# Expert weights move from two buffers to three, with the third in the shared arena, and the weight and table prefetch waits are rewritten

A Trainium2 kernel in raw Bass, reviewed for correctness before it was run.

## The reference

~~~python
import jax, jax.numpy as jnp
from jax import lax
import numpy as np
D_MODEL = 1024
BATCH = 1
SEQ = 2048
DEPTH = 2
CHUNK = 64
D_MIX = D_MODEL
HEAD_DIM = 64
ATT_WIDTH = D_MIX // 2
ATT_HEADS = ATT_WIDTH // HEAD_DIM
ATT_KV_HEADS = ATT_HEADS // 4
ATT_GROUP = ATT_HEADS // ATT_KV_HEADS
KV_WIDTH = ATT_KV_HEADS * HEAD_DIM
WINDOW = 128
WINDOW_CHUNKS = WINDOW // CHUNK
POOL_WIDTH = D_MIX // 4
POOL_WINDOWS = (2, 4, 8, 16)
POOL_GROUPS = len(POOL_WINDOWS)
POOL_GROUP_DIM = POOL_WIDTH // POOL_GROUPS
RET_WIDTH = D_MIX // 4
RET_HEADS = RET_WIDTH // HEAD_DIM
ROPE_BASE = 10000.0
IN_SIZES = (ATT_WIDTH, KV_WIDTH, KV_WIDTH, POOL_WIDTH, RET_WIDTH, RET_WIDTH, RET_WIDTH, RET_WIDTH)
D_IN = sum(IN_SIZES)
IN_SPLITS = [int(s) for s in np.cumsum(IN_SIZES)[:-1]]
N_EXPERTS = 32
N_EXPERT_GROUPS = 8
EXPERTS_PER_GROUP = N_EXPERTS // N_EXPERT_GROUPS
TOP_K = 2
D_EXPERT = D_MODEL // 2
EPS = 1e-6
kernel_name = "hybrid_swa_pool_retention_grouped_moe"
def rms_norm(x, g=None):
    xf = x.astype(jnp.float32)
    y = xf * lax.rsqrt(jnp.mean(xf * xf, axis=-1, keepdims=True) + EPS)
    if g is not None:
        y = y * g.astype(jnp.float32)
    return y.astype(x.dtype)
def rope(x, pos):
    half = x.shape[-1] // 2
    freq = 1.0 / (ROPE_BASE ** (jnp.arange(half, dtype=jnp.float32) / half))
    ang = pos[:, None] * freq[None, :]
    cos = jnp.cos(ang)[None, :, None, :]
    sin = jnp.sin(ang)[None, :, None, :]
    x1, x2 = x[..., :half], x[..., half:]
    return jnp.concatenate([x1 * cos - x2 * sin, x1 * sin + x2 * cos], axis=-1)
def _chunk_context(t):
    nc = t.shape[1]
    parts = []
    for j in range(WINDOW_CHUNKS - 1, -1, -1):
        if j == 0:
            parts.append(t)
        else:
            pad = [(0, 0), (j, 0)] + [(0, 0)] * (t.ndim - 2)
            parts.append(jnp.pad(t, pad)[:, :nc])
    return jnp.concatenate(parts, axis=2)
def sliding_window_sink_attention(q, k, v, q_gain, k_gain, sinks):
    b, s, _ = q.shape
    nc = s // CHUNK
    q = rms_norm(q.reshape(b, s, ATT_HEADS, HEAD_DIM), q_gain)
    k = rms_norm(k.reshape(b, s, ATT_KV_HEADS, HEAD_DIM), k_gain)
    v = v.reshape(b, s, ATT_KV_HEADS, HEAD_DIM)
    qb = q.reshape(b, nc, CHUNK, ATT_KV_HEADS, ATT_GROUP, HEAD_DIM)
    kb = _chunk_context(k.reshape(b, nc, CHUNK, ATT_KV_HEADS, HEAD_DIM))
    vb = _chunk_context(v.reshape(b, nc, CHUNK, ATT_KV_HEADS, HEAD_DIM))
    sc = jnp.einsum('bnqhgd,bnkhd->bnhgqk', qb, kb).astype(jnp.float32) * (HEAD_DIM ** -0.5)
    key_shift = WINDOW_CHUNKS - 1 - jnp.arange(WINDOW_CHUNKS * CHUNK) // CHUNK
    valid = jnp.arange(nc)[:, None] >= key_shift[None, :]
    sc = jnp.where(valid[None, :, None, None, None, :], sc, jnp.finfo(jnp.float32).min)
    sink = jnp.broadcast_to(sinks.astype(jnp.float32).reshape(1, 1, ATT_KV_HEADS, ATT_GROUP, 1, 1),
                            sc.shape[:-1] + (1,))
    p = jax.nn.softmax(jnp.concatenate([sc, sink], axis=-1), axis=-1)[..., :-1]
    o = jnp.einsum('bnhgqk,bnkhd->bnqhgd', p.astype(vb.dtype), vb)
    return o.reshape(b, s, ATT_WIDTH)
def multiscale_pool(u, pool_w, pool_scale):
    b, s, _ = u.shape
    uf = u.astype(jnp.float32)
    cs = jnp.cumsum(uf, axis=1)
    t1 = jnp.arange(1, s + 1, dtype=jnp.float32)[None, :, None]
    outs = []
    for gi, w in enumerate(POOL_WINDOWS):
        sl = slice(gi * POOL_GROUP_DIM, (gi + 1) * POOL_GROUP_DIM)
        c = cs[..., sl]
        shifted = jnp.pad(c, ((0, 0), (w, 0), (0, 0)))[:, :s]
        mean = (c - shifted) / jnp.minimum(t1, float(w))
        outs.append(mean - uf[..., sl])
    d = jnp.stack(outs, axis=2)
    y = jnp.einsum('bsgc,gce->bsge', d, pool_w.astype(jnp.float32)).reshape(b, s, POOL_WIDTH)
    return (y * pool_scale.astype(jnp.float32)).astype(u.dtype)
def retention(q, k, v, g, pos):
    b, s, _ = q.shape
    nc = s // CHUNK
    q = rope(q.astype(jnp.float32).reshape(b, s, RET_HEADS, HEAD_DIM), pos)
    k = rope(k.astype(jnp.float32).reshape(b, s, RET_HEADS, HEAD_DIM), pos) * (HEAD_DIM ** -0.5)
    v = v.astype(jnp.float32).reshape(b, s, RET_HEADS, HEAD_DIM)
    gamma = 1.0 - jnp.power(2.0, -5.0 - jnp.arange(RET_HEADS, dtype=jnp.float32))
    idx = jnp.arange(CHUNK, dtype=jnp.float32)
    diff = idx[:, None] - idx[None, :]
    dmask = jnp.where(diff >= 0, gamma[:, None, None] ** jnp.maximum(diff, 0.0), 0.0)
    qc = q.reshape(b, nc, CHUNK, RET_HEADS, HEAD_DIM)
    kc = k.reshape(b, nc, CHUNK, RET_HEADS, HEAD_DIM)
    vc = v.reshape(b, nc, CHUNK, RET_HEADS, HEAD_DIM)
    inner = jnp.einsum('bnqhd,bnkhd->bnhqk', qc, kc) * dmask
    inner = jnp.einsum('bnhqk,bnkhe->bnqhe', inner, vc)
    zeta = gamma[:, None] ** (CHUNK - 1.0 - idx)[None, :]
    xi = gamma[:, None] ** (idx + 1.0)[None, :]
    kv = jnp.einsum('bnkhd,hk,bnkhe->bnhde', kc, zeta, vc)
    decay = (gamma ** CHUNK)[None, :, None, None]
    def step(state, kv_n):
        return decay * state + kv_n, state
    _, r_prev = lax.scan(step, jnp.zeros((b, RET_HEADS, HEAD_DIM, HEAD_DIM), jnp.float32),
                         jnp.moveaxis(kv, 1, 0))
    r_prev = jnp.moveaxis(r_prev, 0, 1)
    cross = jnp.einsum('bnqhd,hq,bnhde->bnqhe', qc, xi, r_prev)
    y = rms_norm(inner + cross).reshape(b, s, RET_WIDTH)
    return (jax.nn.silu(g.astype(jnp.float32)) * y).astype(g.dtype)
def moe_ffn(h, router_w, router_b, w_gate, w_up, w_down):
    b, s, d = h.shape
    t = b * s
    hf = h.reshape(t, d)
    scores = jax.nn.sigmoid(jnp.dot(hf.astype(jnp.float32), router_w.astype(jnp.float32)))
    biased = (scores + router_b.astype(jnp.float32)).reshape(t, N_EXPERT_GROUPS, EXPERTS_PER_GROUP)
    group_score = lax.top_k(biased, 2)[0].sum(-1)
    _, g_idx = lax.top_k(group_score, 1)
    in_group = jnp.take_along_axis(biased, g_idx[:, :, None], axis=1)[:, 0]
    _, local = lax.top_k(in_group, TOP_K)
    e_idx = g_idx * EXPERTS_PER_GROUP + local
    gate_w = jnp.take_along_axis(scores, e_idx, axis=1)
    gate_w = gate_w / jnp.sum(gate_w, axis=-1, keepdims=True)
    flat_e = e_idx.reshape(-1)
    order = jnp.argsort(flat_e)
    tok = order // TOP_K
    sizes = jnp.bincount(flat_e, length=N_EXPERTS).astype(jnp.int32)
    xs = hf[tok]
    a = lax.ragged_dot(xs, w_gate, sizes)
    u = lax.ragged_dot(xs, w_up, sizes)
    ys = lax.ragged_dot(jax.nn.silu(a) * u, w_down, sizes)
    y = jnp.zeros_like(ys).at[order].set(ys).reshape(t, TOP_K, d)
    out = jnp.einsum('tkd,tk->td', y, gate_w.astype(y.dtype))
    return out.reshape(b, s, d)
def setup_inputs(seed: int = 0) -> dict:
    key = jax.random.key(seed)
    ks = jax.random.split(key, 16)
    f32 = jnp.float32
    n = lambda k, shape, sc: jax.random.normal(k, shape, f32) * sc
    return {
        "x": n(ks[0], (BATCH, SEQ, D_MODEL), 1.0),
        "norm_mix": 1.0 + n(ks[1], (DEPTH, D_MODEL), 0.1),
        "w_in": n(ks[2], (DEPTH, D_MODEL, D_IN), D_MODEL ** -0.5),
        "q_norm": 1.0 + n(ks[3], (DEPTH, HEAD_DIM), 0.1),
        "k_norm": 1.0 + n(ks[4], (DEPTH, HEAD_DIM), 0.1),
        "sinks": n(ks[5], (DEPTH, ATT_HEADS), 0.5),
        "pool_w": n(ks[6], (DEPTH, POOL_GROUPS, POOL_GROUP_DIM, POOL_GROUP_DIM), POOL_GROUP_DIM ** -0.5),
        "pool_scale": 1.0 + n(ks[7], (DEPTH, POOL_WIDTH), 0.1),
        "w_out": n(ks[8], (DEPTH, D_MIX, D_MODEL), 0.5 * D_MIX ** -0.5),
        "norm_ffn": 1.0 + n(ks[9], (DEPTH, D_MODEL), 0.1),
        "router_w": n(ks[10], (D_MODEL, N_EXPERTS), D_MODEL ** -0.5),
        "router_b": n(ks[11], (N_EXPERTS,), 0.01),
        "w_gate": n(ks[12], (DEPTH, N_EXPERTS, D_MODEL, D_EXPERT), D_MODEL ** -0.5),
        "w_up": n(ks[13], (DEPTH, N_EXPERTS, D_MODEL, D_EXPERT), D_MODEL ** -0.5),
        "w_down": n(ks[14], (DEPTH, N_EXPERTS, D_EXPERT, D_MODEL), 0.5 * D_EXPERT ** -0.5),
    }
def reference(x, norm_mix, w_in, q_norm, k_norm, sinks, pool_w, pool_scale, w_out,
              norm_ffn, router_w, router_b, w_gate, w_up, w_down):
    pos = jnp.arange(x.shape[1], dtype=jnp.float32)
    for l in range(DEPTH):
        h = rms_norm(x, norm_mix[l])
        proj = jnp.einsum('bsd,de->bse', h, w_in[l])
        q_a, k_a, v_a, u_b, q_c, k_c, v_c, g_c = jnp.split(proj, IN_SPLITS, axis=-1)
        y_a = sliding_window_sink_attention(q_a, k_a, v_a, q_norm[l], k_norm[l], sinks[l])
        y_b = multiscale_pool(u_b, pool_w[l], pool_scale[l])
        y_c = retention(q_c, k_c, v_c, g_c, pos)
        mix = jnp.concatenate([y_a, y_b, y_c], axis=-1)
        x = x + jnp.einsum('bse,ed->bsd', mix, w_out[l])
        x = x + moe_ffn(rms_norm(x, norm_ffn[l]), router_w, router_b, w_gate[l], w_up[l], w_down[l])
    return x
_drawn_inputs = setup_inputs
def setup_inputs(seed=0):
    import zlib
    import numpy as np
    out = dict(_drawn_inputs(seed))
    spreads = {}
    factors = {'sinks': 6.636}
    for name, (base, spread) in spreads.items():
        noise = np.random.default_rng([zlib.crc32(name.encode()), seed]).standard_normal(out[name].shape)
        drawn = base * np.exp(spread * noise) if base else spread * noise
        out[name] = __import__('jax').numpy.asarray(drawn.astype(out[name].dtype))
    for name, factor in factors.items():
        out[name] = (out[name] * factor).astype(out[name].dtype)
    return out
~~~

## The kernel before

This version passed the check below.

Parts that the change does not touch are left out, as marked.

~~~python
from contextlib import ExitStack
import numpy as np
import concourse.bass as bass
from concourse import mybir
P = 128
SEQ, D, DEPTH = 2048, 1024, 2
TILES = SEQ // P
DC = D // P
DIN = 2048
HD = 64
QW, KVW, UW, RW = 512, 128, 256, 256
Q0, K0, V0 = 0, QW, QW + KVW
U0 = V0 + KVW
RQ0 = U0 + UW
RV0, RG0 = RQ0 + 2 * RW, RQ0 + 3 * RW
NE, DE = 32, 512
FC = DE // P
NT = 168
WIDTHS = (NT,) * 6 + (160,) * 2 + (155,) * 2 + (150,) * 3 + (140,) * 3 + (135,) * 8 + (P,) * 8
GROUPS = tuple(-(-w // 32) for w in WIDTHS)
TURN_GROUPS = sum(GROUPS)
LANE_GROUPS = tuple(sum(GROUPS[b::2]) for b in range(2))
GMAX = max(GROUPS)
PIECE = D // 4
ROUNDS = -(-SEQ // NT)
STRIDE = ROUNDS * NT
PADS = 512
EPS = 1e-6
BIG = 1e30
FIRST = 4096
ARENA = 25016
WINDOWS = (2, 4, 8, 16)
# ... lines 33 to 35 left out
ALU = mybir.AluOpType
ACT = mybir.ActivationFunctionType
X = mybir.AxisListType.X
CONSTS = {}
# ... lines 40 to 46 left out
NCONST = _at
def constant_arrays():
# ... lines 49 to 71 left out
    put("rev8", np.tile(8 - np.arange(8), (P, 1)))
    put("rev32", np.tile(32 - np.arange(32), (P, 1)))
    put("slot0", np.tile(STRIDE * np.arange(NE), (P, 1)))
    put("thr", np.tile(np.arange(ROUNDS), (P, 1)))
    put("keys", np.tile(32 - np.arange(32) + FIRST * 32 * (np.arange(32) == 0), (P, 1)))
    put("place32", np.tile(np.arange(32), (P, 1)))
    put("per_width", np.tile(1.0 / np.array(WIDTHS), (P, 1)))
    put("offset", np.tile((1.015 + FIRST * (np.arange(32) == 0)) / np.array(WIDTHS), (P, 1)))
    put("token", i)
    put("quarter", np.tile(i // 32, (1, GMAX)))
# ... lines 82 to 86 left out
    rot = np.stack([np.cos(ang), np.sin(ang)], 1)[:, :, None, :] * scale[:, None, :, None]
    pads = np.zeros((NE * STRIDE, 2), np.int32)
    pads[:, 0] = 4 * (SEQ + np.arange(NE * STRIDE) % (PADS // 2))
    return {"consts": c.astype(np.float32), "rot": rot.reshape(SEQ, 512).astype(np.float32),
            "pads": pads}
def by_quarters(a, axis):
    n = a.ndim - axis - 1
    a = a.reshape(a.shape[:axis] + (4, DC, 32) + a.shape[axis + 1:])
    return a.swapaxes(axis + 1, axis + 2).reshape(a.shape[:axis] + (D,) + a.shape[a.ndim - n:])
def by_chunks(a):
    return a.reshape(a.shape[:-1] + (4, DC, 32)).swapaxes(-3, -2).reshape(a.shape)
def small_parameters(norm_mix, norm_ffn, q_norm, k_norm, sinks, pool_w, pool_scale, router_w, router_b):
    both = lambda a: np.concatenate([a, a], 1)[:, :, None]
# ... lines 100 to 105 left out
    maps = maps.reshape(DEPTH, P, 2 * P)
    router = np.broadcast_to(router_w.reshape(DC, P, NE).transpose(1, 0, 2).reshape(1, P, DC * NE), (DEPTH, P, DC * NE))
    bias = np.broadcast_to(router_b.reshape(1, 1, NE), (DEPTH, P, NE))
    return np.ascontiguousarray(np.concatenate(
        [per_chunk(norm_mix), per_chunk(norm_ffn), both(q_norm), both(k_norm), heads, maps,
         per_chunk(pool_scale), router, bias, by_quarters(norm_ffn, 1).reshape(DEPTH, P, DC)], 2))
def program(nc, x, small, w_in, w_out, w_gate, w_up, w_down, consts_d, rot_d, pads_d, out):
    hrows = nc.dram_tensor("hrows", (SEQ + PADS, D), F32).ap()
    table = nc.dram_tensor("table", (NE * STRIDE, 2), I32).ap()
    hpieces, opieces = (t.rearrange("t (a c) -> (t a) c", a=4) for t in (hrows, out))
    with ExitStack() as ctx:
        def sb(name, cols, dt=F32):
            return ctx.enter_context(nc.sbuf_tensor(name, [P, cols], dt))
        def sem(name):
            return ctx.enter_context(nc.semaphore(name))
        bank = [ctx.enter_context(nc.psum_tensor(f"bank{i}", [P, 512], F32)) for i in range(8)]
        bA, bB, bC, bD, bE, bF, bIP0, bIP1 = bank
        bIP = [bIP0, bIP1]
        cst = sb("cst", NCONST)
        def const(name, p0=0, p1=P):
            at, n = CONSTS[name]
            return cst[p0:p1, at:at + n]
        ident, before, ones, causal = (const(n) for n in ("ident", "before", "ones", "causal"))
        pool_cur = const("pool_cur").rearrange("p (g n) -> p g n", g=4)
        pool_first = const("pool_first").rearrange("p (g n) -> p g n", g=4)
        pool_prev = const("pool_prev").rearrange("p (g n) -> p g n", g=4)
        wts = sb("wts", 24576)
        win = wts[:, 0:16384].rearrange("p (n d c) -> p n d c", n=4, d=DC)
        wout = wts[:, 16384:24576].rearrange("p (d c) -> p d c", d=DC)
        wexp = wts[:, :].rearrange("p (b g n) -> p b g n", b=2, g=3)
        par = sb("par", 2 * DC + 2 + 8 + 256 + 2 + 256 + 32 + DC)
        gmix, gffn = par[:, 0:8], par[:, 8:16]
        qg, kg, sink = par[:, 16:17], par[:, 17:18], par[:, 18:26]
        pw = par[:, 26:282].rearrange("p (j e) -> p j e", j=2)
        pscale = par[:, 282:284]
        rw = par[:, 284:540].rearrange("p (d e) -> p d e", d=DC)
        rb = par[:, 540:572]
        gffn8 = par[:, 572:580]
        qgs = sb("qgs", 1)
        base = sb("base", 32)
        rounds = sb("rounds", 1, I32)
        tab = sb("tab", NE * GMAX * 2, I32)[:, :].rearrange("p (i g c) -> p i g c", i=NE, g=GMAX)
        quarter = sb("quarter", GMAX, I32)
        order = sb("order", 32, I32)
        stat = sb("stat", 64)
        newton = sb("newton", 48)
        tok = sb("tok", 2)
        arena = sb("arena", ARENA)
        used = {"mix": 0, "moe": 0}
        def part(phase, n):
            at = used[phase]
            used[phase] = at + n
            assert used[phase] <= ARENA, used
            return arena[:, at:at + n]
        xf = [part("mix", D) for _ in range(2)]
        xr = [part("mix", D) for _ in range(2)]
# ... lines 162 to 175 left out
        upv = [part("mix", 256) for _ in range(2)]
        iT = part("mix", 512).rearrange("p (h n) -> p h n", h=4)
        dT = part("mix", 256).rearrange("p (j n) -> p j n", j=2)
        state = [part("mix", 128).rearrange("p (j e) -> p j e", j=2) for _ in range(2)]
        kv = part("mix", 128).rearrange("p (j e) -> p j e", j=2)
        ysq, z = (part("mix", 256).rearrange("p (a j e) -> p a j e", a=2, j=2) for _ in range(2))
        yc = part("mix", 256)
        squares = part("mix", 512).bitcast(mybir.dt.bfloat16)
        eg, sg = part("mix", 256), part("mix", 256)
        mixT = part("mix", D).rearrange("p (d n) -> p d n", d=DC)
        es, sc, bi, mb, mb2 = (part("mix", 32) for _ in range(5))
        r32, oh1, oh2, pick, slots, junk = (part("mix", 32) for _ in range(6))
        g2, g2n = part("mix", 16).rearrange("p (g k) -> p g k", g=8), part("mix", 16).rearrange("p (g k) -> p g k", g=8)
        g8 = [part("mix", 8) for _ in range(6)]
        slotf = part("mix", 2)
        sloti = [sb(f"sloti{b}", 2, I32) for b in range(2)]
        pay = [sb(f"pay{b}", 4, I32) for b in range(2)]
        xg, ysb = ([part("moe", GMAX * PIECE) for _ in range(2)] for _ in range(2))
        xT_all = [part("moe", DC * 32 * GMAX) for _ in range(2)]
        sgm_all, hTm_all = (part("moe", FC * NT) for _ in range(2))
        piece = part("moe", NE * GMAX).bitcast(I32).rearrange("p (i g) -> p i g", i=NE)
        consts_full, pad_rows = sem("consts_full"), sem("pad_rows")
        par_full, wout_full = sem("par_full"), sem("wout_full")
        win_full = [sem(f"win_full{n}") for n in range(4)]
        xf_full, xr_full, rt_full = ([sem(f"{n}_full{b}") for b in range(2)] for n in ("xf", "xr", "rt"))
        x_stored, h_stored, table_clear = sem("x_stored"), sem("h_stored"), sem("table_clear")
        w_full = [[sem(f"w_full{g}{b}") for b in range(2)] for g in range(3)]
        tab_full = [sem(f"tab_full{b}") for b in range(2)]
        slots_written, added = sem("slots_written"), sem("added")
        gathered = [sem(f"gathered{b}") for b in range(2)]
        sumsq_f, hn_ready, pe_hnT, hT_ready = sem("sumsq_f"), sem("hn_ready"), sem("pe_hnT"), sem("hT_ready")
        proj_psum, proj_ready = sem("proj_psum"), sem("proj_ready")
        qk_ready, rope_ready, pe_qkrT = sem("qk_ready"), sem("rope_ready"), sem("pe_qkrT")
        qkT_ready, rT_ready, pe_scores = sem("qkT_ready"), sem("rT_ready"), sem("pe_scores")
        neg_max, exp_done, probs_ready = sem("neg_max"), sem("exp_done"), sem("probs_ready")
        inner_ready, pe_h2T, h2T_ready, pe_router = sem("inner_ready"), sem("pe_h2T"), sem("h2T_ready"), sem("pe_router")
        pe_ykv, kvd_read, ysq_ready, z_ready = sem("pe_ykv"), sem("kvd_read"), sem("ysq_ready"), sem("z_ready")
        exp_gate, silu_ready, yc_ready = sem("exp_gate"), sem("silu_ready"), sem("yc_ready")
        pe_pT, pT_ready, pe_lin, pool_ready = sem("pe_pT"), sem("pT_ready"), sem("pe_lin"), sem("pool_ready")
        pe_ycT, ycT_ready, pe_pv, attn_ready = sem("pe_ycT"), sem("ycT_ready"), sem("pe_pv"), sem("attn_ready")
        vw_ready = sem("vw_ready")
        pe_oproj, x_new = sem("pe_oproj"), sem("x_new")
        sumsq_2, h2n_ready = sem("sumsq_2"), sem("h2n_ready")
        exp_router, picks_ready, pe_rank = sem("exp_router"), sem("picks_ready"), sem("pe_rank")
        rank_read = sem("rank_read")
        slots_ready = sem("slots_ready")
        passed = sem("passed")
        slots_free = sem("slots_free")
        rounds_ready, keys_ready, pe_order = sem("rounds_ready"), sem("keys_ready"), sem("pe_order")
        gu_done, down_done = sem("gu_done"), sem("down_done")
        x_turned, xT_ready = sem("x_turned"), sem("xT_ready")
        y_turned, y_scaled = sem("y_turned"), sem("y_scaled")
        silu_done, hid_ready = sem("silu_done"), sem("hid_ready")
        x_adds = sem("x_adds")
        block = ctx.enter_context(nc.Block())
        def gu_at(f, k, w):
            n = 2 * f + k
            return (bC, bD, bE)[n // 3][:, (n % 3) * w:(n % 3) * w + w]
        def at_width(tile, w):
            n = tile.shape[1] // NT
            return tile[:, 0:n * w].rearrange("p (n w) -> p n w", w=w)
        def xT_at(b, w):
            return xT_all[b].rearrange("p (n w) -> p n w", n=DC)[:, :, 0:w]
        def windows(tile, at, n, stride, w):
            g = -(-w // 32)
            step = w // g
            first = tile[:, at:at + 32]
            return bass.AP(first.tensor, first.offset, [first.ap[0], [stride, n], [step, g], [1, 32]])
        def groups_to(i):
            return sum(GROUPS[:i])
        def lane_groups_to(i):
            return sum(GROUPS[i % 2:i + 1:2])
        def wait_alone(e, s, value):
            e.wait_ge(s, value)
            e.sem_inc(passed, 1)
        def steps(e, run):
            run(0, 0, True, False, False)
            run(1, 1, True, True, False)
            with e.Fori(0, (TILES - 4) // 2) as i:
                run(i * 2 + 2, 0, True, True, True)
                run(i * 2 + 3, 1, True, True, True)
            run(TILES - 2, 0, True, True, True)
            run(TILES - 1, 1, True, True, True)
            run(TILES, 0, False, True, True)
            run(TILES + 1, 1, False, False, True)
        def has_next(s):
            return not isinstance(s, int) or s < TILES - 1
        def experts(run):
            for i in range(NE):
                run(i, i // 2, i % 2, WIDTHS[i])
        def half_count(l, s, b):
            if isinstance(s, int):
                return l * (TILES // 2 * 16) + (s // 2 + 1) * 16
            return l * (TILES // 2 * 16) + s * 8 + (16 if b == 0 else 8)
        def read_rounds(e, l):
            wait_alone(e, rounds_ready, l + 1)
            return e.value_load(rounds[0:1, 0:1], min_val=1, max_val=ROUNDS)
        def rows(t):
            return bass.ds(t * P, P)
        @block.sync
        def _(e):
            e.dma_start(cst[:, :], consts_d).then_inc(consts_full, 16)
            halves = e.alloc_register("sp_halves")
            e.reg_mov(halves, 0)
            with e.Fori(0, DEPTH) as l:
                h0 = e.snap(halves)
                def load_x(dst, full, t):
                    with e.If(l == 0):
                        e.dma_start(dst, x[rows(t), :]).then_inc(full, 16)
                    with e.Else():
                        e.dma_start(dst, out[rows(t), :]).then_inc(full, 16)
                def load_par():
                    e.dma_start(par[:, :], small[bass.ds(l, 1)].rearrange("o p n -> p (o n)")).then_inc(par_full, 16)
                with e.If(l == 0):
                    e.dma_start(xf[0], x[rows(0), :]).then_inc(xf_full[0], 16)
                    load_par()
                wait_alone(e, down_done, h0 * 2 + 1)
                for n in range(3):
                    e.dma_start(win[:, n], w_in[bass.ds(l, 1), :, n * 512:(n + 1) * 512].rearrange(
                        "o (d p) c -> p (o d) c", p=P)).then_inc(win_full[n], 16)
                wait_alone(e, down_done, h0 * 2 + 2)
                with e.If(l > 0):
                    load_par()
# ... lines 299 to 312 left out
                def step(s, b, front, back, tail):
                    t0 = l * TILES + s
                    if tail:
                        wait_alone(e, h2n_ready, t0 - 1)
                        e.dma_start(hrows[rows(s - 2), :], h2n).then_inc(h_stored, 16)
                    if isinstance(s, int) and s == TILES:
                        wait_alone(e, proj_psum, (l + 1) * TILES * 4)
                        load_weights(0, 0)
                    if front:
                        if tail:
                            wait_alone(e, rope_ready, t0 - 1)
                        e.dma_start(rt[b].rearrange("p n h d -> p (n h d)"), rot_d[rows(s), :]).then_inc(rt_full[b], 16)
                        if back:
                            wait_alone(e, hn_ready, t0)
                        if has_next(s):
                            load_x(xf[1 - b], xf_full[1 - b], s + 1)
                        if tail:
                            wait_alone(e, x_stored, (t0 - 1) * 16)
                        load_x(xr[b], xr_full[b], s)
                    if front and not back:
                        rest()
                    if back:
                        wait_alone(e, x_new, t0 * 2)
                        e.dma_start(out[rows(s - 1), :], xr[1 - b]).then_inc(x_stored, 16)
                def load_weights(i, b, n=None):
                    for g in range(2):
                        for k, w in enumerate((w_gate, w_up)):
                            src = w[bass.ds(l, 1), bass.ds(i, 1), :, :].rearrange("o u (p d) f -> p (o u d) f", d=DC)
                            e.dma_start(wexp[:, b, g, k * 2048:(k + 1) * 2048].rearrange("p (d f) -> p d f", d=4),
                                        src[:, 4 * g:4 * g + 4, :]).then_inc(w_full[g][b], 16)
                    if n is not None:
                        wait_alone(e, down_done, n + 1)
                    for k in range(2):
                        src = w_down[bass.ds(l, 1), bass.ds(i, 1), k * 256:(k + 1) * 256, :]
                        e.dma_start(wexp[:, b, 2, k * 2048:(k + 1) * 2048].rearrange("p (f c) -> p f c", f=2),
                                    src.rearrange("o u (f p) c -> p (o u f) c", p=P)).then_inc(w_full[2][b], 16)
                steps(e, step)
                R = read_rounds(e, l)
                wait_alone(e, slots_written, (l + 1) * TILES * 32)
                with e.Fori(0, R) as r:
                    h = e.snap(halves)
                    wait_alone(e, x_adds, h * 2 + 1)
                    def expert(i, half, b, w):
                        n = h * 2 + i
                        index = i if i == 0 else e.value_load(order[0:1, i:i + 1], min_val=0, max_val=NE - 1)
                        slot = e.snap(index * STRIDE + r * w)
                        wait_alone(e, gu_done, n * 2 + 2)
                        g = GROUPS[i]
                        for a in range(4):
                            e.dma_start(tab[32 * a:32 * a + w // g, i, 0:g, :], table[bass.ds(slot, w), :].rearrange(
                                "(g s) c -> s g c", g=g)).then_inc(tab_full[b], 16)
                        if i == 0:
                            with e.If(r > 0):
                                wait_alone(e, down_done, n + 1)
                                load_weights(i, b)
                            wait_alone(e, x_turned, h * 2 + 1)
                        else:
                            load_weights(index, b, n)
                    experts(expert)
                    e.reg_add(halves, halves, NE // 2)
            wait_alone(e, x_adds, e.snap(halves) * 2 + 1)
            e.wait_ge(x_stored, DEPTH * TILES * 16)
            e.wait_ge(h_stored, DEPTH * TILES * 16)
            e.wait_ge(table_clear, DEPTH * 16)
            e.wait_ge(pad_rows, PADS // P * 32)
        @block.gpsimd
        def _(e):
            e.memset(h2n, 0.0)
            for k in range(2):
                e.memset(v0w[k], 0.0)
                e.memset(upv[k], 0.0)
            e.memset(kTr, 0.0)
            e.drain().then_inc(x_adds, 1)
            e.wait_ge(consts_full, 16)
            e.memset(tab, 0)
            e.tensor_copy(quarter[:, :], const("quarter"))
            e.drain()
            e.tensor_copy(tab[:, :, :, 0], const("spare").unsqueeze(1).to_broadcast([P, NE, GMAX]))
            e.drain()
            halves = e.alloc_register("pool_halves")
            e.reg_mov(halves, 0)
            turns = e.alloc_register("pool_turns")
            e.reg_mov(turns, 0)
            with e.Fori(0, DEPTH) as l:
                def step(s, b, front, back, tail):
                    t0 = l * TILES + s
                    o = 1 - b
                    if back:
# ... lines 401 to 440 left out
                R = read_rounds(e, l)
                wait_alone(e, h_stored, (l + 1) * TILES * 16)
                wait_alone(e, x_stored, (l + 1) * TILES * 16)
                e.wait_ge(pad_rows, PADS // P * 32)
                with e.Fori(0, R):
                    h = e.snap(halves)
                    turn = e.snap(turns)
                    def gather(i, b, w):
                        wait_alone(e, tab_full[b], h * 64 + (i // 2 + 1) * 64)
                        e.tensor_tensor(piece[:, i, 0:GROUPS[i]], tab[:, i, 0:GROUPS[i], 0], quarter[:, 0:GROUPS[i]], ALU.add)
                        e.drain()
                        if i >= 2:
                            wait_alone(e, x_turned, h * 2 + i - 1)
                        for g in range(GROUPS[i]):
                            e.indirect_dma_start(xg[b][:, g * PIECE:(g + 1) * PIECE], None, hpieces, bass.IndirectOffsetOnAxis(
                                ap=piece[:, i, g:g + 1].bitcast(U32), axis=0)).then_inc(gathered[b], 16)
                    def add(i, b, w):
                        for g in range(GROUPS[i]):
                            wait_alone(e, y_scaled, turn * TURN_GROUPS + groups_to(i) + g + 1)
                            e.indirect_dma_start(opieces, bass.IndirectOffsetOnAxis(
                                ap=piece[:, i, g:g + 1].bitcast(U32), axis=0), ysb[b][:, g * PIECE:(g + 1) * PIECE], None,
                                compute_op=ALU.add).then_inc(added, 16)
                        wait_alone(e, added, (turn * TURN_GROUPS + groups_to(i + 1)) * 16)
                        e.nop().then_inc(x_adds, 1)
                    def expert(i, half, b, w):
                        gather(i, b, w)
                        if i >= 2:
                            add(i - 2, b, WIDTHS[i - 2])
                    experts(expert)
                    for i in (NE - 2, NE - 1):
                        add(i, i % 2, WIDTHS[i])
                    e.reg_add(halves, halves, NE // 2)
                    e.reg_add(turns, turns, 1)
        @block.scalar
        def _(e):
            halves = e.alloc_register("act_halves")
            e.reg_mov(halves, 0)
            turns = e.alloc_register("act_turns")
            e.reg_mov(turns, 0)
            a = nc.scalar.activation
            with e.Fori(0, DEPTH) as l:
# ... lines 482 to 486 left out
                def step(s, b, front, back, tail):
                    t0 = l * TILES + s
                    o = 1 - b
                    if back:
# ... lines 491 to 544 left out
                R = read_rounds(e, l)
                with e.Fori(0, R):
                    h = e.snap(halves)
                    turn = e.snap(turns)
                    def y_scale(i, b):
                        e.wait_ge(y_turned, h * 2 + i + 2)
                        for g in range(GROUPS[i]):
                            y = ysb[b][:, g * PIECE:(g + 1) * PIECE]
                            a(y, y, ACT.Copy, scale=tab[:, i, g, 1:2].bitcast(F32)).then_inc(y_scaled, 1)
                    def expert(i, half, b, w):
                        n = h * 2 + i
                        sgm = at_width(sgm_all, w)
                        if i > 0:
                            y_scale(i - 1, 1 - b)
                        e.wait_ge(gu_done, n * 2 + 5)
                        a(sgm[:, 0:2], bC[:, 0:3 * w].rearrange("p (k n) -> p k n", n=w)[:, 0::2], ACT.Silu).then_inc(silu_done, 1)
                        a(sgm[:, 2], gu_at(2, 0, w), ACT.Silu).then_inc(silu_done, 1)
                        e.wait_ge(gu_done, n * 2 + 6)
                        a(sgm[:, 3], gu_at(3, 0, w), ACT.Silu).then_inc(silu_done, 1)
                    experts(expert)
                    y_scale(NE - 1, 1)
                    e.reg_add(halves, halves, NE // 2)
                    e.reg_add(turns, turns, 1)
        @block.vector
        def _(e):
            v = nc.vector
            e.nop().then_inc(rank_read, 1)
            e.nop().then_inc(slots_free, 2)
            e.nop().then_inc(gu_done, 4)
            e.nop().then_inc(down_done, 2)
            e.nop().then_inc(y_turned, 1)
            halves = e.alloc_register("dve_halves")
            e.reg_mov(halves, 0)
            turns = e.alloc_register("dve_turns")
            e.reg_mov(turns, 0)
            def rstd(dst, src, n):
                w = dst.shape[1]
# ... lines 582 to 595 left out
            def bc(ap, shape):
                return ap.to_broadcast(shape)
            def norm_front(l, s):
                e.wait_ge(sumsq_f, l * TILES + s + 1)
                rstd(stat[:, 1:2], stat[:, 0:1], D)
            e.wait_ge(consts_full, 16)
            with e.Fori(0, DEPTH) as l:
# ... lines 603 to 610 left out
                def hT_of(s):
                    e.wait_ge(pe_hnT, l * TILES + s + 1)
                    for k in range(2):
                        v.tensor_tensor(hT[:, 4 * k:4 * k + 4], (bA, bB)[k][:, :].rearrange("p (d n) -> p d n", d=4),
                                        bc(gmix[:, 4 * k:4 * k + 4].unsqueeze(2), [P, 4, P]), ALU.mult)
                    e.drain().then_inc(hT_ready, 1)
                e.wait_ge(x_adds, e.snap(halves) * 2 + 1)
                hn_of(0, 0)
                def step(s, b, front, back, tail):
                    t0 = l * TILES + s
                    o = 1 - b
                    if not (back or tail):
# ... lines 623 to 703 left out
                    if back:
# ... lines 705 to 718 left out
                        else:
                            e.wait_ge(h_stored, (t0 - 1) * 16)
                        v.tensor_scalar(h2n, xr[o], stat[:, 5:6], None, ALU.mult).then_inc(h2n_ready, 1)
                    elif tail:
# ... lines 723 to 732 left out
                def route(l, s, b):
                    e.wait_ge(exp_router, l * TILES + s - 1)
                    v.tensor_scalar(es, es, 1.0, None, ALU.add)
                    e.drain()
# ... lines 737 to 771 left out
                def place(l, s, b):
                    t0 = l * TILES + s
                    e.wait_ge(slots_free, t0 - 1)
                    v.tensor_scalar(pay[b][:, :].bitcast(F32).rearrange("p (k c) -> p k c", k=2)[:, :, 1], stat[:, 6:8],
# ... lines 776 to 820 left out
                R = read_rounds(e, l)
                with e.Fori(0, R):
                    h = e.snap(halves)
                    turn = e.snap(turns)
                    def x_in(i, n, b, w):
                        xT = xT_at(b, w)
                        e.wait_ge(gathered[b], (turn * LANE_GROUPS[b] + lane_groups_to(i)) * 16)
                        if i >= 2:
                            e.wait_ge(gu_done, n * 2 + 2)
                        step = w // GROUPS[i]
                        for g in range(GROUPS[i]):
                            x_piece = xg[b][:, g * PIECE:(g + 1) * PIECE]
                            v.transpose(windows(xT_all[b], g * step, DC, 32 * GMAX, 32), x_piece)
                            e.drain()
                        e.nop().then_inc(x_turned, 1)
                        v.tensor_tensor(xT, xT, bc(gffn8.unsqueeze(2), [P, DC, w]), ALU.mult).then_inc(xT_ready, 1)
                    def y_turn(i, n, b, w):
                        e.wait_ge(down_done, n + 3)
                        if i >= 2:
                            e.wait_ge(x_adds, n)
# ... lines 841 to 846 left out
                    x_in(0, h * 2, 0, WIDTHS[0])
                    def expert(i, half, b, w):
                        n = h * 2 + i
                        sgm, hTm = at_width(sgm_all, w), at_width(hTm_all, w)
                        if i >= 1:
                            y_turn(i - 1, n - 1, 1 - b, WIDTHS[i - 1])
                        if i < NE - 1:
                            x_in(i + 1, n + 1, 1 - b, WIDTHS[i + 1])
                        e.wait_ge(silu_done, n * 3 + 1)
                        v.tensor_tensor(hTm[:, 0], sgm[:, 0], gu_at(0, 1, w), ALU.mult).then_inc(hid_ready, 1)
                        e.wait_ge(silu_done, n * 3 + 2)
                        v.tensor_tensor(hTm[:, 1:3], sgm[:, 1:3], bD[:, 0:3 * w].rearrange("p (k n) -> p k n", n=w)[:, 0::2],
                                        ALU.mult).then_inc(hid_ready, 1)
                        e.wait_ge(silu_done, n * 3 + 3)
                        v.tensor_tensor(hTm[:, 3], sgm[:, 3], gu_at(3, 1, w), ALU.mult).then_inc(hid_ready, 1)
                    experts(expert)
                    y_turn(NE - 1, h * 2 + NE - 1, 1, WIDTHS[-1])
                    e.reg_add(halves, halves, NE // 2)
                    e.reg_add(turns, turns, 1)
        @block.tensor
        def _(e):
            halves = e.alloc_register("pe_halves")
            e.reg_mov(halves, 0)
            mm = nc.tensor.matmul
            def tr(dst, src, m=P):
                return nc.tensor.transpose(dst, src, ident[0:m, 0:m])
            e.wait_ge(consts_full, 16)
            with e.Fori(0, DEPTH) as l:
                e.wait_ge(y_turned, e.snap(halves) * 2 + 1)
                e.wait_ge(par_full, (l + 1) * 16)
                def step(s, b, front, back, tail):
                    t0 = l * TILES + s
                    o = 1 - b
                    first = isinstance(s, int) and s == 1
                    def chunk(n, part=(0, DC)):
                        if not front:
                            return
                        if part[0] == 0:
                            if n == 0:
                                e.wait_ge(hT_ready, t0 + 1)
                            e.wait_ge(win_full[n], (l + 1) * 16)
                            if n < 2 and tail:
                                e.wait_ge(x_new, (t0 - 2) * 2 + n + 1)
                            if n >= 2 or first:
# ... lines 891 to 895 left out
                    def y_at(a, j):
                        return (bE, bF)[a][:, 256 + 64 * j:320 + 64 * j]
                    def hn_transposes(t):
                        e.wait_ge(hn_ready, l * TILES + t + 1)
                        for d in range(DC):
                            i = tr((bA, bB)[d // 4][:, (d % 4) * P:(d % 4) * P + P], hn[:, d * P:(d + 1) * P])
# ... lines 902 to 1032 left out
                                if n == 2 and k == 0:
                                    e.wait_ge(attn_ready, t0)
                                if n == 6 and k == 0:
                                    e.wait_ge(ycT_ready, t0)
                                i = mm(bIP[k][:, :], mixT[:, d], wout[:, d, 512 * k:512 * k + 512], start=(n == 0), stop=(n == DC - 1))
                            i.then_inc(pe_oproj, 1)
                            if k == 0 and tail:
                                rank(t0)
                            if k == 0 and front and has_next(s):
                                hn_transposes(s + 1)
                    elif front:
                        hn_transposes(s + 1)
                steps(e, step)
                e.wait_ge(keys_ready, l + 1)
                mm(bB[:, 0:64], ones, hot_keys[:, :], start=True, stop=True).then_inc(pe_order, 1)
                R = read_rounds(e, l)
                e.wait_ge(x_new, (l + 1) * TILES * 2)
                wait_alone(e, rank_read, (l + 1) * TILES + 1)
                with e.Fori(0, R):
                    h = e.snap(halves)
                    def hidden(b, f, k, d, w):
                        xT = xT_at(b, w)
                        lhs = wexp[:, b, d // 4, k * 2048 + d % 4 * 512 + f * P:k * 2048 + d % 4 * 512 + f * P + P]
                        start = d == 0 and k == 0 and f != 1
                        return mm(gu_at(f, k, w), lhs, xT[:, d, 0:w], start=start, stop=(d == DC - 1), skip_group_check=True)
                    def expert(i, half, b, w):
                        n = h * 2 + i
                        hTm = at_width(hTm_all, w)
                        e.wait_ge(xT_ready, n + 1)
                        wait_alone(e, w_full[0][b], (h + half + 1) * 32)
                        for d in range(4):
                            for k in range(2):
                                for f in range(FC):
                                    hidden(b, f, k, d, w)
                        wait_alone(e, w_full[1][b], (h + half + 1) * 32)
                        for f in range(FC):
                            for k in range(2):
                                for d in range(4, DC):
                                    j = hidden(b, f, k, d, w)
                            if f >= 2:
                                j.then_inc(gu_done, 1)
                        e.wait_ge(y_turned, n + 1)
                        wait_alone(e, w_full[2][b], (h + half + 1) * 32)
                        for f in range(FC):
                            if f != 2:
                                wait_alone(e, hid_ready, n * 3 + (1, 2, 2, 3)[f])
                            for d in range(DC):
                                lhs = wexp[:, b, 2, f * D + d * P:f * D + d * P + P]
                                dst = (bF, bIP0, bIP1)[d // 3][:, (d % 3) * w:(d % 3) * w + w]
                                j = mm(dst, lhs, hTm[:, f, 0:w], start=(f == 0 and d % 3 == 0), stop=(f == FC - 1), skip_group_check=True)
                        j.then_inc(down_done, 1)
                    experts(expert)
                    e.reg_add(halves, halves, NE // 2)
_SMALL = ["norm_mix", "norm_ffn", "q_norm", "k_norm", "sinks", "pool_w", "pool_scale", "router_w", "router_b"]
def kernel(**inputs):
    import concourse.bacc as bacc
    from concourse.bass_utils import run_bass_kernel_spmd
    nc = bacc.Bacc("TRN2", target_bir_lowering=False, num_devices=1)
    inputs = {name: np.ascontiguousarray(a) for name, a in inputs.items()}
    arrays = {"x": inputs["x"].reshape(SEQ, D), "small": small_parameters(*(inputs[n] for n in _SMALL))}
    arrays.update((name, inputs[name]) for name in ("w_in", "w_out"))
    arrays.update((name, by_quarters(inputs[name], 2)) for name in ("w_gate", "w_up"))
    arrays["w_down"] = by_chunks(inputs["w_down"])
    arrays.update(constant_arrays())
    arrays = {f"in_{name}": a for name, a in arrays.items()}
    args = [nc.dram_tensor(name, a.shape, mybir.dt.from_np(a.dtype), kind="ExternalInput").ap()
            for name, a in arrays.items()]
    out = nc.dram_tensor("out", (SEQ + PADS, D), F32, kind="ExternalOutput").ap()
    program(nc, *args, out)
    r = run_bass_kernel_spmd(nc, [arrays], core_ids=[0]).results[0]["out"]
    return r[:SEQ].reshape(1, SEQ, D)
~~~

## The change

The mixture-of-experts phase is to prefetch weights further ahead. Two weight buffers stay in `wts`, and a third of 12288 columns takes arena space left free in the expert phase, so expert i uses buffer `i % 3`. The sync engine then waits only for expert n-3 to release a buffer, and it requests each expert's slot-table rows without first waiting on the matmuls. The tensor engine counts loads per buffer with `weights_to` and a running turn number.

~~~diff
--- before.py
+++ after.py
@@ -131,9 +131,8 @@
         pool_prev = const("pool_prev").rearrange("p (g n) -> p g n", g=4)
         wts = sb("wts", 24576)
         win = wts[:, 0:16384].rearrange("p (n d c) -> p n d c", n=4, d=DC)
         wout = wts[:, 16384:24576].rearrange("p (d c) -> p d c", d=DC)
-        wexp = wts[:, :].rearrange("p (b g n) -> p b g n", b=2, g=3)
         par = sb("par", 2 * DC + 2 + 8 + 256 + 2 + 256 + 32 + DC)
         gmix, gffn = par[:, 0:8], par[:, 8:16]
         qg, kg, sink = par[:, 16:17], par[:, 17:18], par[:, 18:26]
         pw = par[:, 26:282].rearrange("p (j e) -> p j e", j=2)
@@ -192,15 +191,17 @@
         pay = [sb(f"pay{b}", 4, I32) for b in range(2)]
         xg, ysb = ([part("moe", GMAX * PIECE) for _ in range(2)] for _ in range(2))
         xT_all = [part("moe", DC * 32 * GMAX) for _ in range(2)]
         sgm_all, hTm_all = (part("moe", FC * NT) for _ in range(2))
+        wexp = [wts[:, 12288 * k:12288 * k + 12288].rearrange("p (g n) -> p g n", g=3) for k in range(2)]
+        wexp.append(part("moe", 12288).rearrange("p (g n) -> p g n", g=3))
         piece = part("moe", NE * GMAX).bitcast(I32).rearrange("p (i g) -> p i g", i=NE)
         consts_full, pad_rows = sem("consts_full"), sem("pad_rows")
         par_full, wout_full = sem("par_full"), sem("wout_full")
         win_full = [sem(f"win_full{n}") for n in range(4)]
         xf_full, xr_full, rt_full = ([sem(f"{n}_full{b}") for b in range(2)] for n in ("xf", "xr", "rt"))
         x_stored, h_stored, table_clear = sem("x_stored"), sem("h_stored"), sem("table_clear")
-        w_full = [[sem(f"w_full{g}{b}") for b in range(2)] for g in range(3)]
+        w_full = [[sem(f"w_full{g}{b}") for b in range(3)] for g in range(3)]
         tab_full = [sem(f"tab_full{b}") for b in range(2)]
         slots_written, added = sem("slots_written"), sem("added")
         gathered = [sem(f"gathered{b}") for b in range(2)]
         sumsq_f, hn_ready, pe_hnT, hT_ready = sem("sumsq_f"), sem("hn_ready"), sem("pe_hnT"), sem("hT_ready")
@@ -244,8 +245,10 @@
         def groups_to(i):
             return sum(GROUPS[:i])
         def lane_groups_to(i):
             return sum(GROUPS[i % 2:i + 1:2])
+        def weights_to(i):
+            return i // 3 + 1
         def wait_alone(e, s, value):
             e.wait_ge(s, value)
             e.sem_inc(passed, 1)
         def steps(e, run):
@@ -337,15 +340,15 @@
                 def load_weights(i, b, n=None):
                     for g in range(2):
                         for k, w in enumerate((w_gate, w_up)):
                             src = w[bass.ds(l, 1), bass.ds(i, 1), :, :].rearrange("o u (p d) f -> p (o u d) f", d=DC)
-                            e.dma_start(wexp[:, b, g, k * 2048:(k + 1) * 2048].rearrange("p (d f) -> p d f", d=4),
+                            e.dma_start(wexp[b][:, g, k * 2048:(k + 1) * 2048].rearrange("p (d f) -> p d f", d=4),
                                         src[:, 4 * g:4 * g + 4, :]).then_inc(w_full[g][b], 16)
                     if n is not None:
-                        wait_alone(e, down_done, n + 1)
+                        wait_alone(e, down_done, n)
                     for k in range(2):
                         src = w_down[bass.ds(l, 1), bass.ds(i, 1), k * 256:(k + 1) * 256, :]
-                        e.dma_start(wexp[:, b, 2, k * 2048:(k + 1) * 2048].rearrange("p (f c) -> p f c", f=2),
+                        e.dma_start(wexp[b][:, 2, k * 2048:(k + 1) * 2048].rearrange("p (f c) -> p f c", f=2),
                                     src.rearrange("o u (f p) c -> p (o u f) c", p=P)).then_inc(w_full[2][b], 16)
                 steps(e, step)
                 R = read_rounds(e, l)
                 wait_alone(e, slots_written, (l + 1) * TILES * 32)
@@ -355,20 +358,23 @@
                     def expert(i, half, b, w):
                         n = h * 2 + i
                         index = i if i == 0 else e.value_load(order[0:1, i:i + 1], min_val=0, max_val=NE - 1)
                         slot = e.snap(index * STRIDE + r * w)
-                        wait_alone(e, gu_done, n * 2 + 2)
                         g = GROUPS[i]
                         for a in range(4):
                             e.dma_start(tab[32 * a:32 * a + w // g, i, 0:g, :], table[bass.ds(slot, w), :].rearrange(
                                 "(g s) c -> s g c", g=g)).then_inc(tab_full[b], 16)
                         if i == 0:
                             with e.If(r > 0):
                                 wait_alone(e, down_done, n + 1)
-                                load_weights(i, b)
-                            wait_alone(e, x_turned, h * 2 + 1)
+                                load_weights(i, 0)
                         else:
-                            load_weights(index, b, n)
+                            if i == 1:
+                                wait_alone(e, x_turned, h * 2 + 1)
+                                wait_alone(e, h_stored, (l + 1) * TILES * 16)
+                                wait_alone(e, x_stored, (l + 1) * TILES * 16)
+                            wait_alone(e, gu_done, n * 2)
+                            load_weights(index, i % 3, n)
                     experts(expert)
                     e.reg_add(halves, halves, NE // 2)
             wait_alone(e, x_adds, e.snap(halves) * 2 + 1)
             e.wait_ge(x_stored, DEPTH * TILES * 16)
@@ -866,8 +872,10 @@
         @block.tensor
         def _(e):
             halves = e.alloc_register("pe_halves")
             e.reg_mov(halves, 0)
+            turns = e.alloc_register("pe_turns")
+            e.reg_mov(turns, 0)
             mm = nc.tensor.matmul
             def tr(dst, src, m=P):
                 return nc.tensor.transpose(dst, src, ident[0:m, 0:m])
             e.wait_ge(consts_full, 16)
@@ -1049,41 +1057,44 @@
                 e.wait_ge(x_new, (l + 1) * TILES * 2)
                 wait_alone(e, rank_read, (l + 1) * TILES + 1)
                 with e.Fori(0, R):
                     h = e.snap(halves)
-                    def hidden(b, f, k, d, w):
+                    turn = e.snap(turns)
+                    def hidden(b, c, f, k, d, w):
                         xT = xT_at(b, w)
-                        lhs = wexp[:, b, d // 4, k * 2048 + d % 4 * 512 + f * P:k * 2048 + d % 4 * 512 + f * P + P]
+                        lhs = wexp[c][:, d // 4, k * 2048 + d % 4 * 512 + f * P:k * 2048 + d % 4 * 512 + f * P + P]
                         start = d == 0 and k == 0 and f != 1
                         return mm(gu_at(f, k, w), lhs, xT[:, d, 0:w], start=start, stop=(d == DC - 1), skip_group_check=True)
                     def expert(i, half, b, w):
                         n = h * 2 + i
                         hTm = at_width(hTm_all, w)
                         e.wait_ge(xT_ready, n + 1)
-                        wait_alone(e, w_full[0][b], (h + half + 1) * 32)
+                        c, full = i % 3, turn * (32 * weights_to(NE - 1 - (NE - 1 - i % 3) % 3)) + weights_to(i) * 32
+                        wait_alone(e, w_full[0][c], full)
                         for d in range(4):
                             for k in range(2):
                                 for f in range(FC):
-                                    hidden(b, f, k, d, w)
-                        wait_alone(e, w_full[1][b], (h + half + 1) * 32)
+                                    hidden(b, c, f, k, d, w)
+                        wait_alone(e, w_full[1][c], full)
                         for f in range(FC):
                             for k in range(2):
                                 for d in range(4, DC):
-                                    j = hidden(b, f, k, d, w)
+                                    j = hidden(b, c, f, k, d, w)
                             if f >= 2:
                                 j.then_inc(gu_done, 1)
                         e.wait_ge(y_turned, n + 1)
-                        wait_alone(e, w_full[2][b], (h + half + 1) * 32)
+                        wait_alone(e, w_full[2][c], full)
                         for f in range(FC):
                             if f != 2:
                                 wait_alone(e, hid_ready, n * 3 + (1, 2, 2, 3)[f])
                             for d in range(DC):
-                                lhs = wexp[:, b, 2, f * D + d * P:f * D + d * P + P]
+                                lhs = wexp[c][:, 2, f * D + d * P:f * D + d * P + P]
                                 dst = (bF, bIP0, bIP1)[d // 3][:, (d % 3) * w:(d % 3) * w + w]
                                 j = mm(dst, lhs, hTm[:, f, 0:w], start=(f == 0 and d % 3 == 0), stop=(f == FC - 1), skip_group_check=True)
                         j.then_inc(down_done, 1)
                     experts(expert)
                     e.reg_add(halves, halves, NE // 2)
+                    e.reg_add(turns, turns, 1)
 _SMALL = ["norm_mix", "norm_ffn", "q_norm", "k_norm", "sinks", "pool_w", "pool_scale", "router_w", "router_b"]
 def kernel(**inputs):
     import concourse.bacc as bacc
     from concourse.bass_utils import run_bass_kernel_spmd
~~~

## The check

The check is the build for the chip, then a run in the instruction-level simulator with its race detector on. The run must end, and the outputs must be finite and agree with the reference within bounds. The ways it can end:

A. it passes
B. a data race: two accesses to the same memory (SBUF, PSUM or DRAM) that nothing orders, a PSUM bank conflict among them
C. a semaphore race: a wait that different increments can meet, or an increment or clear that is not ordered with a wait and can change what the wait sees
D. deadlock or hang: instructions wait on each other for ever, whether the build finds the cycle, the simulator stops, or the run times out
E. NaN or inf turns up in an output or on the way
F. wrong values: finite, but they differ from the reference by more than the check allows
G. a read of memory that was never written or still holds another tile's data, or an access out of bounds
H. the build refuses the kernel: no space, an operand or instruction that the hardware rules do not allow, or a check of the builder such as low-precision accumulation
I. the chip stops the program with an error

## The review, before the run

**Space.** The moe parts are 6144 (xg, ysb) + 3072 (xT) + 1344 (sgm, hTm) + 12288 + 192 (piece) = 23040, within `ARENA = 25016`. Buffers 0 and 1 keep the old `wts` ranges. Three more semaphores are cheap.

**Weight counts.** Each load adds 32 to each `w_full[g][c]`. One turn has 11, 11 and 10 loads for c = 0, 1, 2. The expression `weights_to(NE - 1 - (NE - 1 - i % 3) % 3)` picks experts 30, 31 and 29, which gives 11, 11 and 10. Safe.

**Weight reuse.**
- `gu_done` starts at 4 and gains 2 per expert, so `gu_done >= 2n` means experts through n-3 are done.
- `down_done` starts at 2, so `down_done >= n` means the same. Both match a ring of three.
- At a turn boundary, buffer 1 was last used by expert 31, which `2n` does not cover at i = 1. The wait `x_turned, h * 2 + 1` does, because the vector engine ran `y_turn(31)` first.
- For i = 0 with r > 0, `down_done, n + 1` covers expert 30.
- In the next layer, `h0 * 2 + 1` and `h0 * 2 + 2` still cover the users of `win` and `wout`.

**Third buffer against the mix phase.**
- Before the first write, the sync engine waits for `x_turned`, `h_stored` and `x_stored`.
- `x_turned` follows the whole vector mix phase and the Pool's first gather, so it also covers the tensor and Pool work.
- On the way back, every engine passes expert 29's `down_done` through `y_turn(31)`, `y_scaled` or `x_adds`.
- One doubt remains. `v0w`, `upv` and `kTr` are zeroed once, before the layer loop, and the new buffer probably covers some of them. If layer 1 relies on zero blocks there, it gets wrong values. If the zeros only keep the first read finite, weights do no harm. The use is not shown.

**`order`.** The read for i = 1 now precedes the `x_turned` wait. It is safe if `order` is written before `rounds_ready`, which is likely but hidden.

**Table memory.** Each expert has its own `tab[:, i]`. The start-of-turn `x_adds` wait covers the previous turn's readers. The bytes are safe.

**`tab_full`, the least trusted place.** There are still two semaphores, chosen by the parity of i, and each expert adds 4 × 16 = 64. The Pool waits for `h * 64 + (i // 2 + 1) * 64`. For that count to identify expert i's transfers, the transfers of i+2 must start only after this wait, or after the sync engine has seen expert i's table transfers complete.

The old `wait_alone(e, gu_done, n * 2 + 2)` ahead of the table DMAs ensured it. It meant expert n-2's gate/up matmuls were done, hence n-2 was gathered, hence its table wait had passed. That line is gone.

In the first turn:
- i = 1 adds to `tab_full[1]`, then the sync engine waits for `x_turned >= 1`, which concerns only expert 0.
- At i = 2, `gu_done >= 4` and `down_done >= 2` are met by the initial increments.
- i = 3 then adds to `tab_full[1]` with nothing ordering it after the Pool's `>= 64` wait for expert 1. Nobody need have seen expert 1's table transfers complete.

In steady state, the last wait before table DMA n is `down_done >= n - 1`, so expert n-4 is done. Through `hid_ready` this implies `x_in(n-3)` and the Pool's table wait for n-3. The wait for n-2, on the same semaphore as n, comes after `add(n-5)` and is not implied. The chain is one expert short.

The Trainium skill's DMA page says completion is not FIFO per issuing engine, and that two in-flight DMAs sharing a semaphore can fill a count early. So increments of expert 3 can meet expert 1's wait. Timing usually hides this, but a detector that goes by ordering should report it. Three semaphores, or a wait on the Pool's consumption, would close it.

**Deadlock.** In steady state table n needs only expert n-4, and the hidden product of n-1 needs table n. There is no cycle.

Chances: A 24%, B 10%, C 48%, D 2%, E 2%, F 11%, G 1%, H 1%, I 1%.

Forecast: C.

## The result

The version failed with a semaphore race.

~~~text
SemaphoreRace: SP (I-595) increments semaphore 127:tab_full1 from 64 to 80 and is not ordered after Pool (I-2421)'s wait for it >= 64, which can be met by SP (I-491) (incremented it to 16), SP (I-492) (incremented it to 32), SP (I-493) (incremented it to 48), SP (I-494) (incremented it to 64) and also by SP (I-492) (incremented it to 32), SP (I-493) (incremented it to 48), SP (I-494) (incremented it to 64) and this update: on hardware the wait may pass after either.
~~~

## The repair

A later version passed the same check. Against the failing version:

~~~diff
--- before.py
+++ after.py
@@ -353,18 +353,20 @@
                 R = read_rounds(e, l)
                 wait_alone(e, slots_written, (l + 1) * TILES * 32)
                 with e.Fori(0, R) as r:
                     h = e.snap(halves)
                     wait_alone(e, x_adds, h * 2 + 1)
                     def expert(i, half, b, w):
                         n = h * 2 + i
                         index = i if i == 0 else e.value_load(order[0:1, i:i + 1], min_val=0, max_val=NE - 1)
                         slot = e.snap(index * STRIDE + r * w)
+                        if i >= 2:
+                            wait_alone(e, x_turned, h * 2 + i - 1)
                         g = GROUPS[i]
                         for a in range(4):
                             e.dma_start(tab[32 * a:32 * a + w // g, i, 0:g, :], table[bass.ds(slot, w), :].rearrange(
                                 "(g s) c -> s g c", g=g)).then_inc(tab_full[b], 16)
                         if i == 0:
                             with e.If(r > 0):
                                 wait_alone(e, down_done, n + 1)
                                 load_weights(i, 0)
                         else:
~~~

## Why

**The fault.** The change deleted `wait_alone(e, gu_done, n * 2 + 2)`, which stood on the sync engine ahead of the four table DMAs of each expert. It left `tab_full` as two semaphores shared by experts of equal parity. The line looked like part of the weight-buffer protocol, but it also kept two experts' table loads from being in flight on one semaphore.

**The counts in the message.** Each expert issues four table DMAs, each with `.then_inc(tab_full[b], 16)`, so it adds 64. In the first turn `tab_full[1]` belongs to experts 1, 3, 5 and so on. I-491 to I-494 take it from 0 to 64, so they are expert 1's four loads. I-595 takes it from 64 to 80, so it is the first of expert 3's.

The Pool's wait is `wait_alone(e, tab_full[b], h * 64 + (i // 2 + 1) * 64)`. With h = 0 and i = 1 the threshold is 64.

**Why nothing orders them.** Between expert 1's and expert 3's table DMAs the sync engine makes these waits:
- At i = 1 it waits for `x_turned` at 1, which concerns expert 0's input, and for the stores of the mix phase.
- At i = 1 and i = 2, `gu_done` is wanted at 2 and 4, and `down_done` at 1 and 2. The vector engine's initial increments of 4 and 2 already meet these.

None of them depends on the Pool's wait for expert 1, which follows `gather(0)` in Pool order. Expert 3's first 16 can therefore arrive while that wait is pending. As the tool says, I-492, I-493, I-494 and I-595 could make up the 64 with I-491 still unfinished.

The deleted line closed this. At n = 3 it asked for `gu_done` at 8, that is 4 + 2 × 2, so experts 0 and 1 had run their gate and up products. Expert 1's products need `x_in(1)`, which needs its gathers, which the Pool issues after the table wait.

By the code, experts 4 to 31 of a turn have the same gap. The last wait before table DMA n is `down_done` at n - 1, which finishes expert n - 4 and reaches back only to the table wait of n - 3. The message reports only the first case.

**The repair.** It is one pair of lines: `if i >= 2:` with `wait_alone(e, x_turned, h * 2 + i - 1)` before the table DMAs. `x_turned` gains 1 per `x_in`, so this value means that expert i - 2 of this turn has been turned. `x_in(i - 2)` waits on `gathered`, whose increments come from gathers issued after the Pool's table wait for i - 2. The previous wait on the same semaphore has therefore passed before its next increment.

For i = 0 and 1 the earlier users are experts 30 and 31 of the previous turn, and `wait_alone(e, x_adds, h * 2 + 1)` already covers those.

This is a cure, since the threshold can now be met in only one way. It does not bring a deadlock: everything that `x_in(i - 2)` needs from the sync engine was requested earlier. The repair holds no other line. The three weight buffers, `weights_to` and the new boundary waits stand unchanged in the version that passed.

**Not settled.** How often the wait would really pass early is not shown, nor what the new wait costs in prefetch distance.

## On a chip

It could do harm: the Pool might compute `piece` from rows of `tab` that have not landed, then gather and add at wrong row numbers. This rests on the Trainium skill's page "DMA: Bandwidth & Descriptors", which reports stale reads on trn2 when two in-flight DMAs share a semaphore, and on the code. No chip run of this kernel is shown, and the weight loads between the two table loads may make the event rare.

## The review in hindsight

The forecast was C and the cause was the reported one. The deciding step was to ask of the deleted `gu_done, n * 2 + 2` line what else it ordered besides weights, and to count the waits from expert 1 to expert 3: "i = 3 then adds to `tab_full[1]` with nothing ordering it after the Pool's `>= 64` wait for expert 1." That is the pair of increments and the threshold in the message.

The steady-state count, "The chain is one expert short", also fits the repair, which waits for exactly the missing expert. The "wait on the Pool's consumption" offered as a fix is in substance what was done, by way of `x_turned`. The three-semaphore alternative was not run.

The doubts about zeroed blocks under the third buffer and about the earlier read of `order` did not bear out in this check: the repaired version leaves both as they were and passes.

## What to carry to other kernels

When a change deletes or weakens a wait, list every semaphore whose increments follow it on that engine, not only the buffer it seems to guard. For each semaphore that several in-flight DMAs share, show that the consumer's wait for one batch has passed, or that the issuing engine has seen that batch complete, before the next batch's first increment is issued. Separate destination memory for each batch does not help if the count is shared. Trace the first trips with the initial increments put in, since those can make a wait pass without ordering anything.
